# A change to a kernel

A Trainium2 kernel in raw Bass. Each change is traced through the code before it is run; then its result is given, and at the end why.

## The inputs

From the reference program:

~~~python
D_MODEL = 1024
BATCH = 1
SEQ = 512
DEPTH = 2
NSA_HEADS = 8
NSA_KV_HEADS = 2
NSA_GROUP = NSA_HEADS // NSA_KV_HEADS
HEAD_DIM = 64
ROPE_DIMS = HEAD_DIM // 4
ROPE_THETA = 500000.0
CMP_BLOCK = 32
CMP_STRIDE = 16
CMP_HIDDEN = 2 * HEAD_DIM
SLC_BLOCK = 64
SLC_TOPK = 16
WINDOW = 512
Q_BLOCK = 128
SLC_Q_CHUNK = 32
NSA_WIDTH = NSA_HEADS * HEAD_DIM
KV_WIDTH = NSA_KV_HEADS * HEAD_DIM
S5_WIDTH = 256
S5_GROUP_CH = 16
S5_GROUPS = S5_WIDTH // S5_GROUP_CH
S5_STATE = 64
N_BRANCHES = 2
N_EXPERT_GROUPS = 4
EXPERTS_PER_GROUP = 8
N_EXPERTS = N_EXPERT_GROUPS * EXPERTS_PER_GROUP
EXPERT_TOP_K = 2
EXPERT_FF = 512
MOE_BLOCK = 128
RMS_EPS = 1e-6
NEG_BIG = -1e30
IN_COLS = NSA_WIDTH + 6 * KV_WIDTH + 3 * NSA_HEADS + S5_WIDTH + N_BRANCHES * D_MODEL
kernel_name = 'hybrid_nsa_s5_hiermoe_trunk'
~~~

The reference program's inputs, by name, type and shape:

~~~text
x: float32 [1, 512, 1024]
positions: int32 [1, 512]
norm_mix: float32 [2, 1024]
norm_ffn: float32 [2, 1024]
w_in: float32 [2, 1024, 3608]
q_gain: float32 [2, 64]
k_gain: float32 [2, 64]
cmp_k_pos: float32 [2, 32, 64]
cmp_k_w1: float32 [2, 2048, 128]
cmp_k_w2: float32 [2, 128, 64]
cmp_v_pos: float32 [2, 32, 64]
cmp_v_w1: float32 [2, 2048, 128]
cmp_v_w2: float32 [2, 128, 64]
s5_a_re: float32 [2, 16, 64]
s5_a_im: float32 [2, 16, 64]
s5_log_dt: float32 [2, 16]
s5_b_re: float32 [2, 16, 64, 16]
s5_b_im: float32 [2, 16, 64, 16]
s5_c_re: float32 [2, 16, 16, 64]
s5_c_im: float32 [2, 16, 16, 64]
s5_d: float32 [2, 256]
s5_glu: float32 [2, 256, 512]
proj_nsa: float32 [2, 512, 1024]
proj_s5: float32 [2, 256, 1024]
w_out: float32 [2, 1024, 1024]
router_group: float32 [2, 1024, 4]
router_group_bias: float32 [2, 4]
router_expert: float32 [2, 1024, 32]
router_expert_bias: float32 [2, 32]
expert_gate: float32 [2, 32, 1024, 512]
expert_up: float32 [2, 32, 1024, 512]
expert_down: float32 [2, 32, 512, 1024]
~~~

## The kernel

This version passes the check below. Parts that the changes do not touch are left out, as marked.

~~~python
from contextlib import ExitStack
import itertools
import numpy as np
import concourse.bass as bass
from concourse import mybir
F32 = mybir.dt.float32
I32 = mybir.dt.int32
BF16 = mybir.dt.bfloat16
ALU = mybir.AluOpType
ACT = mybir.ActivationFunctionType
AX = mybir.AxisListType
P = 128
D = 1024
S = 512
NT = S // P
KD = D // P
DEPTH = 2
HEADS = 8
KVH = 2
GRP = HEADS // KVH
DH = 64
HALF = 8
NCMP = 31
CSTR = 16
CBLK = 32
NST = 8
# ... lines 27 to 29 left out
CH = 2 * SCH
NE = 32
FF = 512
KF = FF // P
CAP = 64
NROOT = 16
PAIRS = NE // 2
NR = 4 + NE
EPS = 1e-6
# ... lines 39 to 44 left out
PI_2 = float(np.float32(np.float64(int((TWO_PI - PI_1) * 2 ** 21)) / 2 ** 21))
PI_3 = float(np.float32(TWO_PI - PI_1 - PI_2))
# ... lines 47 to 49 left out
CHUNKS = ([("w_in", C_Q, KD, CW), ("w_in", C_Q + CW, KD, CW), ("w_in", C_KS, KD, CW), ("w_in", C_U, KD, CW),
           ("w_in", C_KC, KD, CW)]
          + [("w_in", C_GA + CW * (g // 2), KD, CW) for g in GATES[::2]]
          + [("proj_s5", 0, 2, D), ("proj_nsa", 0, 4, 512), ("proj_nsa", 512, 4, 512)])
NRING = 4
KEEP = (4, 3, 6, 1)
RING_AT = [0, 1, 2] + [3, 3] + [(c + 2) % NRING for c in range(5, len(CHUNKS))]
def chunk_before(c):
    return max((i for i in range(c) if RING_AT[i] == RING_AT[c]), default=None)
TOKS = [[("tok", c, t) for c in range(2, 6)] for t in range(NT)]
# ... lines 60 to 66 left out
FILL = [("gate", i) for i in GATES[:7]] + [("z", m) for m in range(4)] + [("gate", i) for i in GATES[7:]]
FIDX = {g: i for i, g in enumerate(FILL)}
FLEN = [KD if g[0] == "gate" else 2 for g in FILL]
FILLED = 7
# ... lines 71 to 76 stand in the diff
    ends = [sum(FLEN[FILLED:i + 1]) for i in range(len(FILL))]
    return [next((n for n, d in enumerate(at) if d >= e), len(at)) for e in ends]
FILL_STEP = fill_steps()
GATE_S5_AT = FILL_STEP[FIDX[("z", 3)]] // 2 + 1
def fills_ending(step):
    return [i for i in range(FILLED, len(FILL)) if FILL_STEP[i] == step]
# ... lines 83 to 89 left out
def trunk(nc, a, out):
    with ExitStack() as ctx:
        def sb(name, shape, dt=F32):
            return ctx.enter_context(nc.sbuf_tensor(name, shape, dt))
        sems = {"mix": [], "exp": []}
        def sem(name, part="mix"):
# ... lines 96 to 99 left out
        x = sb("x", [P, NT, D])
        h = sb("h", [P, NT, D])
        hT = sb("hT", [P, KD, S])
        raw = h
        mergedT = hT
        spare_slot = sb("spare_slot", [P, KD * FF])
# ... lines 106 to 115 left out
        slots = [spare_slot] + [view(k, KD * FF) for k in (114, 0, 16, 32, 48)] + [h.rearrange("p t d -> p (t d)")]
        slots += [view(k, KD * FF) for k in (64, 80)] + [hT.rearrange("p k s -> p (k s)")]
        NSLOT = len(slots)
        BODY = 8
        LOADS = 6 * BODY
        KINDS = ("gate", "up", "down")
        def uses(s):
            return len(range(s, LOADS, NSLOT))
        def last_load(s):
# ... lines 125 to 130 stand in the diff
        hid = view(104.25, FF)
        actT = view(106.25, KF, P)
        yslot = view(110, D)
        ytok = [slots[8 + t // 2].rearrange("p (t k d) -> p t k d", t=2, k=2)[:, t % 2] for t in (2, 3, 0, 1)]
        share = spare_slot[:, 0:NT * P].rearrange("p (t c) -> p t c", t=NT)
        share_b = spare_slot[:, NT * P:2 * NT * P].rearrange("p (t c) -> p t c", t=NT)
        shareT = spare_slot[:, 2 * NT * P:3 * NT * P].rearrange("p (t c) -> p t c", t=NT)
        ring = [view(8 * i, KD * CW) for i in range(NRING)]
# ... lines 139 to 141 left out
        w_last = view(64, KD, CW + 24)
# ... lines 143 to 162 left out
        sq = view(122, D)
        spare = spare_slot
        w_glu = spare[:, D:2 * D].rearrange("p (k n) -> p k n", k=2)
        bbt = spare[:, 2 * D:2 * D + 512].rearrange("p (i t c) -> p i t c", i=4, t=NST)
        sbm = spare[:, 2 * D + 512:2 * D + 768].rearrange("p (i t c) -> p i t c", i=2, t=NST)
        toep = spare[:, 0:D].rearrange("p (t i c) -> p t i c", t=NST, i=S5L)
# ... lines 169 to 182 left out
        before = h[:, 2, 0:P]
# ... lines 184 to 186 left out
        iota_i = h[:, 3, 0:P].bitcast(I32)
# ... lines 188 to 204 left out
        g_mix = sb("g_mix", [P, KD])
# ... lines 206 to 219 left out
        stat = sb("stat", [P, 3, 4])
# ... lines 221 to 230 left out
        table = sb("table", [P, 2, P], I32)
# ... lines 232 to 236 left out
        MAXR = S // CAP
        x_rows = nc.dram_tensor("x_rows", (S, D + NROOT), F32, kind="Internal").ap()
        y_rows = nc.dram_tensor("y_rows", (2 * S, D), F32, kind="Internal").ap()
        cnt = sb("cnt", [P, 13])
        rounds = sb("rounds", [P, 2], I32)
        bank = ctx.enter_context(nc.psum_tensor("bank", [P, 8, 512], F32))
# ... lines 243 to 249 left out
        mix_clear = sem("mix_clear", None)
        exp_clear = sem("exp_clear", None)
        pe_left = sem("pe_left", None)
        x_tile = [sem(f"x_tile{t}", None) for t in range(NT)]
# ... lines 254 to 259 left out
        gain_in = sem("gain_in")
        mix_in = sem("mix_in")
        head_in = sem("head_in")
        norm = {}
        for n in ("sums", "mean", "root", "h", "tr", "hT"):
            norm["mix", n] = sem(f"mix_{n}")
        for n in ("sums", "mean", "root", "rstd", "h"):
            norm["ffn", n] = sem(f"ffn_{n}")
# ... lines 268 to 320 left out
        y_near = sem("y_near", "exp")
# ... lines 322 to 325 left out
        slot_in = [sem(f"slot_in{i}", "exp") for i in range(NSLOT)]
        gate_free = sem("gate_free", "exp")
        up_free = sem("up_free", "exp")
        down_free = sem("down_free", "exp")
# ... lines 330 to 340 left out
        y_ready = sem("y_ready", "exp")
        y_out = sem("y_out", "exp")
        half_done = sem("half_done", "exp")
        comb_step = sem("comb_step", "exp")
        y_tok = [sem(f"y_tok{i}", "exp") for i in range(NT)]
        act_chain = sem("act_chain")
        dve_chain = sem("dve_chain")
        N_POOL = 21
        EMPTY = 4096
# ... lines 350 to 360 left out
        class Chain:
            def __init__(self, eng, s):
                self.eng, self.s, self.n = eng, s, 0
            def __call__(self, ins):
                ins.then_inc(self.s, 1)
                self.n += 1
                return self.n
            def sync(self, n=None):
                self.eng.wait_ge(self.s, self.n if n is None else n)
            def do(self, ins):
                self(ins)
                self.sync()
        def wait_reg(eng, s, value):
            eng.wait_ge(s, value)
            eng.sem_inc(tick, 1)
        def leave(eng, s):
            eng.drain().then_inc(s, 1)
        def enter(eng, s, l):
            wait_reg(eng, s, l + 1)
        def lay(name, l):
            ap = a[name]
            if len(ap.shape) == 2:
                return ap[bass.ds(l, 1), :].rearrange("o n -> (o n)")
            if len(ap.shape) == 3:
                return ap[bass.ds(l, 1), :, :].rearrange("o m n -> (o m) n")
            return ap[bass.ds(l, 1), :, :, :].rearrange("o g m n -> (o g) m n")
        block = ctx.enter_context(nc.Block())
        @block.gpsimd
        def _(pool):
            n = [0]
            def step(ins):
                ins.then_inc(pool_const, 1)
                n[0] += 1
            step(pool.iota(half_i, [[SCH, 2]], base=0, channel_multiplier=1))
            step(pool.memset(ident[:, :], 0.0))
            step(pool.memset(causal[:, :], 0.0))
            step(pool.memset(before[:, :], 1.0))
# ... lines 398 to 404 stand in the diff
            step(pool.affine_select(out=causal[:, :], in_=causal[:, :], compare_op=ALU.is_ge, fill=BIG,
                                    base=0, pattern=[[-1, P]], channel_multiplier=1))
            step(pool.affine_select(out=before[:, :], in_=before[:, :], compare_op=ALU.is_gt, fill=0.0,
                                    base=0, pattern=[[1, P]], channel_multiplier=-1))
            step(pool.affine_select(out=cmpmask[:, :, :], in_=cmpmask[:, :, :], compare_op=ALU.is_ge, fill=BIG,
                                    base=-(CBLK - 1), pattern=[[P, NT], [-CSTR, NCMP + 1]], channel_multiplier=1))
            step(pool.affine_select(out=some[:, :], in_=some[:, :], compare_op=ALU.is_ge, fill=0.0,
                                    base=-(CBLK - 1), pattern=[[0, 1]], channel_multiplier=1))
            step(pool.memset(ones_h[:, :], 1.0))
            step(pool.memset(qstat[:, :, :], 1.0))
            pool.wait_ge(pool_const, n[0])
            step(pool.tensor_copy(ident_h[:, :], ident[:, :]))
            step(pool.tensor_copy(causal_h[:, :], causal[:, :]))
            step(pool.tensor_copy(cmpmask_h[:, :, :], cmpmask[:, :, :]))
            step(pool.tensor_copy(before_h[:, :], before[:, :]))
            step(pool.tensor_copy(iota_f[:, :], iota_i))
            step(pool.tensor_copy(row_f[:, :, :], row_i))
            assert n[0] == N_POOL
            pool.sem_inc(mix_clear, 1)
            pool.sem_inc(exp_clear, 1)
            with pool.Fori(0, DEPTH) as l:
# ... lines 426 to 431 left out
                def gather(idx):
                    pool.indirect_dma_start(xrow, None, x_rows[:, :], bass.IndirectOffsetOnAxis(ap=idx, axis=0),
                                            bounds_check=S - 1, oob_is_err=False).then_inc(rows_in, 16)
                def scatter(idx):
                    pool.indirect_dma_start(y_rows[:, :], bass.IndirectOffsetOnAxis(ap=idx, axis=0), yslot, None,
# ... lines 437 to 439 left out
                gather(table[:, 1, 0:1])
# ... lines 441 to 443 left out
                for s in sems["mix"]:
                    pool.sem_clear(s)
                pool.sem_inc(mix_clear, 1)
                pool.wait_ge(y_blank, 32)
                pool.wait_ge(rounds_ready, 1)
                earlier = pool.value_load(rounds[0:1, 1:2], min_val=0, max_val=PAIRS * (MAXR - 1))
                with pool.Fori(0, earlier + (PAIRS - 2)) as it:
                    wait_reg(pool, xg_ready, it * 3 + 7)
                    pool.tensor_copy(slot_tok[:, :], table[:, 1, bass.ds(it + 2, 1)]).then_inc(slot_copied, 1)
                    wait_reg(pool, slot_copied, it + 1)
                    gather(slot_tok[:, :])
                    wait_reg(pool, y_ready, it * 2 + 4)
                    pool.tensor_copy(slot_row[:, :], table[:, 0, bass.ds(it, 1)]).then_inc(row_copied, 1)
                    wait_reg(pool, row_copied, it + 1)
                    scatter(slot_row[:, :])
                    wait_reg(pool, y_out, it * 16 + 16)
                    pool.sem_inc(yslot_free, 1)
                wait_reg(pool, y_ready, earlier * 2 + 2 * (PAIRS - 2) + 4)
                pool.tensor_copy(slot_row[:, :], table[:, 0, bass.ds(earlier + (PAIRS - 2), 1)]).then_inc(row_copied, 1)
                wait_reg(pool, row_copied, earlier + (PAIRS - 1))
                scatter(slot_row[:, :])
                wait_reg(pool, y_out, earlier * 16 + 16 * (PAIRS - 1))
                pool.sem_inc(yslot_free, 1)
                wait_reg(pool, rows_in, earlier * 16 + 16 * PAIRS)
# ... lines 468 to 473 left out
        def _(sp):
            sp.dma_start(x[:, 0, :], a["x"][0][0:P, :]).then_inc(x_tile[0], 16)
            with sp.Fori(0, DEPTH) as l:
                def small(s, dst, src):
                    sp.dma_start(dst, src, allow_slow_non_contiguous=True).then_inc(s, 16)
                def weights(c):
                    name, col, k, n = CHUNKS[c]
                    if chunk_before(c) is not None:
                        sp.wait_ge(*last_use(chunk_before(c)))
                    dst = ring[RING_AT[c]].rearrange("p (k n) -> p k n", k=k)
                    if name == "proj_nsa":
                        src = lay(name, l)[:, col:col + n].rearrange("(j g d) n -> j d g n", j=KVH, g=GRP)
                        for j in range(KVH):
                            for g in range(GRP):
                                sp.dma_start(dst[DH * j:DH * j + DH, g, :], src[j, :, g, :]).then_inc(ring_in[RING_AT[c]], 16)
                    else:
                        src = lay(name, l)[:, col:col + n].rearrange("(k p) n -> p k n", p=P)
                        sp.dma_start(dst, src).then_inc(ring_in[RING_AT[c]], 16)
                enter(sp, mix_clear, l)
                small(gain_in, g_mix[:, :], lay("norm_mix", l).rearrange("(k p) -> p k", p=P))
# ... lines 494 to 496 left out
                wait_reg(sp, pe_left, l + 1)
                sp.dma_start(w_last, lay("w_in", l)[:, C_KS + CW:C_KS + 2 * CW + 24].rearrange("(k p) n -> p k n", p=P))\
# ... lines 499 to 525 left out
                small(mix_in, w_glu, lay("s5_glu", l).rearrange("(k p) n -> p k n", p=P))
                enter(sp, exp_clear, l)
                rows = y_rows.rearrange("(s k) d -> s k d", k=2)
                for k in range(2):
# ... lines 530 to 542 stand in the diff
                    sp.dma_start(w_o[:, :, cols], lay("w_out", l)[:, cols].rearrange("(k p) n -> p k n", p=P))\
                      .then_inc(w_o_in[c], 16)
                sp.wait_ge(sT_ready, 2)
                for i in range(2):
                    load(i, 0)
                sp.wait_ge(merged, KD)
                for i in range(2, 7):
                    load(i, i // 6)
                sp.wait_ge(out_mm, 2 * NT)
                leave(sp, left_mix)
                sp.wait_ge(x_out, 32 * NT)
                load(7, 1)
                sp.wait_ge(rows_in, 16)
                for i in range(8, NSLOT):
                    load(i, 1)
# ... lines 558 to 579 stand in the diff
                sp.dma_start(out[0][P * t:P * t + P, :], x[:, t, :]).then_inc(out_sem, 16)
            sp.wait_ge(out_sem, 16 * NT)
        N_S5_IN = 16 * (2 + 2 + 2 + 2 + 1)
        def ring_count(c):
            return sum(16 * HEADS if CHUNKS[i][0] == "proj_nsa" else 16 for i in range(c + 1) if RING_AT[i] == RING_AT[c])
        @block.tensor
        def _(pe):
# ... lines 587 to 589 left out
            def turn(t):
                pe.wait_ge(norm["mix", "h"], t + 1)
                for q in range(2):
                    i = 2 * t + q
                    if i >= 4:
                        pe.wait_ge(norm["mix", "hT"], i - 3)
                    for k in range(4):
                        m = pe.transpose(bank[:, 4 + i % 4, P * k:P * k + P],
                                         h[:, t, P * (4 * q + k):P * (4 * q + k) + P], ident[:, :])
                    m.then_inc(norm["mix", "tr"], 1)
            def mm(dst, pairs):
                for i, (w, m) in enumerate(pairs):
                    r = pe.matmul(dst, w, m, start=(i == 0), stop=(i == len(pairs) - 1))
                return r
            filled = [0, 0]
            def fill(n):
                for _ in range(n):
# ... lines 607 to 609 left out
                    kind, m = FILL[i]
                    if k == 0 and i:
                        pe.wait_ge(fill_evac, i)
                    if kind == "gate":
                        w = chunk(5 + GATES.index(m) // 2)
                        lhs, rhs = w[:, k, P * (m % 2):P * (m % 2) + P], hT[:, k, :]
# ... lines 616 to 618 left out
                    last = k == FLEN[i] - 1
# ... lines 620 to 623 left out
            def group(g):
# ... lines 625 to 628 left out
                kind = g[0]
                if kind == "tok" and g[1] == 2:
                    pe.wait_ge(norm["mix", "hT"], 2 * g[2] + 2)
# ... lines 632 to 680 left out
            def s5_step(g):
                kind = g[0]
# ... lines 683 to 717 left out
                else:
                    pe.wait_ge(states_ready, 2)
                    for k in range(2):
                        for i in range(S5L):
                            cols = slice(S5J * i, S5J * i + S5J)
# ... lines 723 to 732 left out
            def scores(n):
# ... lines 734 to 736 left out
                for i in range(4):
# ... lines 738 to 740 left out
                    rows = slice(DH * j, DH * j + DH)
# ... lines 742 to 820 left out
            def prefix(t):
                pe.wait_ge(member_ready, t + 1)
                dst = bank[:, 6 + t % 2, 64:64 + NE]
# ... lines 824 to 840 left out
            def project_out_and_route():
                pe.wait_ge(merged, KD)
                for t in range(NT):
# ... lines 844 to 851 left out
                    out_part(t, 0, 6, KD)
# ... lines 853 to 855 left out
                    if t == NT - 1:
                        out_part(t, 1, 3, 5)
                        turn_x(t, 0)
                        out_part(t, 1, 5, KD - 1)
                        logits(t, 0)
                        out_part(t, 1, KD - 1, KD)
                    else:
                        out_part(t, 1, 3, KD)
# ... lines 864 to 873 left out
            def experts():
                pe.wait_ge(rounds_ready, 1)
                nb = pe.value_load(rounds[0:1, 0:1], min_val=1, max_val=MAXR)
                earlier = pe.value_load(rounds[0:1, 1:2], min_val=0, max_val=PAIRS * (MAXR - 1))
                def turn_rows():
                    for k in range(KD):
                        r = pe.transpose(bank[:, k // 4, P * (k % 4):P * (k % 4) + P],
# ... lines 881 to 905 stand in the diff
                            r = pe.transpose(bank[:, 7, P * t:P * t + P], share[:, t, :], ident[:, :])
                        r.then_inc(shares_turned, 1)
                    else:
                        wait_reg(pe, rows_in, it * 16 + 32)
                        turn_rows()
                    wait_reg(pe, act_ready, it + 1)
                    for f in range(KF):
# ... lines 913 to 924 stand in the diff
                keep_at_work(KEEP[3])
                with pe.Fori(0, nb * (PAIRS // BODY) - 1) as q:
                    for pp in range(BODY):
                        pair(pp, q * BODY, False)
# ... lines 929 to 952 stand in the diff
                group(("u", 0))
                group(("u", 1))
                s5_step(("s5c", 0))
                for c in range(2, 6):
                    group(("tok", c, 2))
                s5_step(("s5l", 0))
                group(("kc", 0))
                group(("vc", 0))
                s5_step(("s5k", 0))
                for c in range(2, 6):
                    group(("tok", c, 3))
                s5_step(("s5v", 0))
                for t in range(NT):
                    group(("tq", t))
                    group(("tk", t))
                group(("hid", 0))
                group(("cmp", 0))
                group(("cmp", 1))
                s5_step(("s5y", 0))
                assert filled == [FILLED, 0]
                group(("tkc", 0))
# ... lines 974 to 988 left out
                enter(pe, exp_clear, l)
# ... lines 990 to 993 left out
        def _(act):
            def square(l, t):
                act.wait_ge(x_tile[t], 16 * (l + 1))
                if t:
                    act.wait_ge(norm["mix", "sums"], t)
                act.activation(squares, x[:, t, :], ACT.Square, accum_out=stat[:, 0, t:t + 1])\
                   .then_inc(norm["mix", "sums"], 1)
            def root(t):
                act.wait_ge(norm["mix", "mean"], t + 1)
                act.activation(stat[:, 2, t:t + 1], stat[:, 1, t:t + 1], ACT.Sqrt).then_inc(norm["mix", "root"], 1)
            def ffn_square(t, c):
                act.wait_ge(x_mixed, 2 * t + c + 1)
                act.activation(junk, x[:, t, 512 * c:512 * c + 512], ACT.Square, accum_out=halves[:, c, t:t + 1])\
                   .then_inc(norm["ffn", "sums"], 1)
            def ffn_norm(t):
# ... lines 1009 to 1015 left out
                act.wait_ge(norm["ffn", "sums"], 2 * t + 1)
                ffn_square(t, 1)
                act.dma_start(x_rows[P * t:P * t + P, 0:D], x[:, t, :]).then_inc(x_out, 16)
                act.wait_ge(norm["ffn", "mean"], t + 1)
                act.activation(stat[:, 2, t:t + 1], stat[:, 1, t:t + 1], ACT.Sqrt).then_inc(norm["ffn", "root"], 1)
                act.wait_ge(norm["ffn", "rstd"], t + 1)
                act.dma_start(x_rows[P * t:P * t + P, D:D + NROOT], row_root[:, t, :]).then_inc(x_out, 16)
            def evac(g):
# ... lines 1024 to 1026 left out
                kind = g[0]
# ... lines 1028 to 1032 left out
                elif kind in ("kc", "vc"):
                    o = 1 if kind == "vc" else 0
                    for hh in range(KVH):
                        rows = slice(DH * hh, DH * hh + DH)
# ... lines 1037 to 1058 left out
            def qk_roots(t):
                cols = slice(16 * t, 16 * t + 16) if t < NT else slice(64, 66)
                act.wait_ge(qk_mean, t + 1)
                act.activation(qstat[:, 2, cols], qstat[:, 1, cols], ACT.Sqrt).then_inc(qk_root, 1)
            def evac_fill(i):
                act.wait_ge(fill_done, i + 1)
                kind, m = FILL[i]
# ... lines 1066 to 1099 left out
            for t in range(1, NT):
                act.dma_start(x[:, t, :], a["x"][0][P * t:P * t + P, :]).then_inc(x_tile[t], 16)
            act.wait_ge(dve_const, N_DVE_CONST)
            act.dma_start(pos_i[:, 0:NT], a["positions"][0].rearrange("(t p) -> p t", p=P),
                          allow_slow_non_contiguous=True).then_inc(x_in, 16)
            act.dma_start(pos_i[0:NCMP, NT:NT + 1],
                          a["positions"][0, CBLK - 1:S].rearrange("(c o) -> c o", o=1)[0:(NCMP - 1) * CSTR + 1:CSTR, :],
                          allow_slow_non_contiguous=True).then_inc(x_in, 16)
# ... lines 1108 to 1124 stand in the diff
                    act.wait_ge(rope_angle, 2)
                    act.activation(sint[:, :, :], ang, ACT.Sin).then_inc(rope_done, 1)
                    act.activation(cost[:, :, :], angc, ACT.Sin).then_inc(rope_done, 1)
                act.wait_ge(s5_in, N_S5_IN)
# ... lines 1129 to 1182 left out
                enter(act, exp_clear, l)
# ... lines 1184 to 1189 left out
                leave(act, left_mix)
                act.wait_ge(rounds_ready, 1)
                nb = act.value_load(rounds[0:1, 0:1], min_val=1, max_val=MAXR)
# ... lines 1193 to 1199 stand in the diff
                    wait_reg(act, half_done, it + 1)
                    wait_reg(act, yslot_free, it + 1)
                    act.activation(yslot[:, 0:512], bank[:, 4, :], ACT.Copy).then_inc(y_ready, 1)
                    wait_reg(act, down_free, it + 1)
                    act.activation(yslot[:, 512:1024], bank[:, 5, :], ACT.Copy).then_inc(y_ready, 1)
                leave(act, left_exp)
        @block.vector
        def _(dve):
            TT, TS, STT = dve.tensor_tensor, dve.tensor_scalar, dve.scalar_tensor_tensor
            def bc(ap, n):
                shape = list(ap.shape)
                return ap.unsqueeze(len(shape)).broadcast_to(shape + [n])
# ... lines 1212 to 1214 left out
            def reduce_angle(link, src, k, sin_in, cos_in, last):
                link.do(TS(k, src, 1.0 / TWO_PI, ROUND, ALU.mult, ALU.add))
                link.do(TS(k, k, ROUND, None, ALU.subtract))
                link.do(STT(sin_in, k, -PI_1, src, ALU.mult, ALU.add))
# ... lines 1219 to 1221 left out
                link.do(TS(k, cos_in, float(np.pi), TWO_PI, ALU.is_gt, ALU.mult))
                link.do(TT(cos_in, cos_in, k, ALU.subtract))
                TS(cos_in, cos_in, PI_MAX, -PI_MAX, ALU.min, ALU.max).then_inc(last, 1)
                TS(sin_in, sin_in, PI_MAX, -PI_MAX, ALU.min, ALU.max).then_inc(last, 1)
# ... lines 1226 to 1228 left out
            for i in range(HALF):
                m = dve.memset(invf[:, i:i + 1], float(inv[i]))
            m.then_inc(dve_const, 1)
            for i in range(NE):
                m = dve.memset(desc[:, i:i + 1], float(NE - i))
            m.then_inc(dve_const, 1)
            for i in range(8):
                m = dve.memset(thr[:, i:i + 1], float(CAP * (i + 1)))
# ... lines 1237 to 1239 left out
            link0 = Chain(dve, sem("rope_chain", None))
            def angles():
                link0.do(TS(half_i, half_i, SCH, SCH, ALU.bitwise_and, ALU.bitwise_xor))
                link0.do(dve.tensor_copy(of_half[:, :], half_i))
                link0.do(TS(of_half[:, :], of_half[:, :], 1.0 / SCH, None, ALU.mult))
                dve.wait_ge(x_in, 32)
                link0.do(dve.tensor_copy(posf, pos_i))
# ... lines 1247 to 1277 stand in the diff
                for g in range(2):
                    TS(scm[:, :, :, DH * g:DH * g + DH], c_rows, of_half[:, g:g + 1], None, ALU.mult).then_inc(c_placed, 1)
                do(TS(v(LRE), sa[:, 0, :], -1e-4, None, ALU.min))
# ... lines 1281 to 1291 left out
                do(dve.reciprocal(v(DEN), v(DEN)))
# ... lines 1293 to 1301 left out
                for i, (f, m) in enumerate(((FRE, 0), (FIM, 1), (FRE, 1), (FIM, 0))):
                    do(TT(bbt[:, i, :, :], bc(v(f), SCH), sbm[:, m, :, :], ALU.mult))
                for i, op in ((0, ALU.subtract), (1, ALU.add)):
                    for g in range(2):
                        rows = slice(DH * g, DH * g + DH)
                        link(TT(bbw[rows, i, :, SCH * g:SCH * g + SCH], bbt[rows, 2 * i, :, :], bbt[rows, 2 * i + 1, :, :], op))
# ... lines 1308 to 1340 left out
                def sums_qk(t):
                    if t < NT:
                        rows, cols, width, src = slice(0, P), slice(16 * t, 16 * t + 16), D, raw[:, t, :]
                        dve.wait_ge(pj_evac, GIDX[("tok", 5, t)] + 1)
                    else:
                        rows, cols, width, src = slice(0, NCMP), slice(64, 66), P, kcraw[0:NCMP, :]
# ... lines 1347 to 1350 left out
                    TS(qstat[:, 1, cols], qstat[:, 0, cols], 1.0 / DH, EPS, ALU.mult, ALU.add).then_inc(qk_mean, 1)
# ... lines 1352 to 1439 left out
                for i in range(S5L):
                    for b in range(i, S5L):
                        d = b - i
                        dst = toep[CH * (S5L - 1 - i):CH * (S5L - i), :, b, :]
                        src = bank[CH * d:CH * d + CH, S5B, 0:NST * CH].rearrange("p (t c) -> p t c", t=NST)
# ... lines 1445 to 1535 left out
                def mix_in_x(t, c):
                    dve.wait_ge(out_mm, 2 * t + c + 1)
                    xv = x[:, t, 512 * c:512 * c + 512]
                    STT(xv, bank[:, c, :], 0.5, xv, ALU.mult, ALU.add).then_inc(x_mixed, 1)
                def rstd(t):
                    dve.wait_ge(norm["ffn", "sums"], 2 * t + 2)
                    do(TT(stat[:, 1, t:t + 1], halves[:, 0, t:t + 1], halves[:, 1, t:t + 1], ALU.add))
                    TS(stat[:, 1, t:t + 1], stat[:, 1, t:t + 1], 1.0 / D, EPS, ALU.mult, ALU.add).then_inc(norm["ffn", "mean"], 1)
                    dve.wait_ge(norm["ffn", "root"], t + 1)
                    dve.reciprocal(row_root[:, t, :], stat[:, 2, t:t + 1].broadcast_to([P, NROOT])).then_inc(norm["ffn", "rstd"], 1)
                    dve.wait_ge(norm["ffn", "rstd"], t + 1)
                def choose(t):
# ... lines 1548 to 1558 left out
                    for k in range(2):
                        first = place[:, FIRST, t, k:k + 1]
# ... lines 1561 to 1565 left out
                def assign(t):
# ... lines 1567 to 1571 left out
                    do(TS(pl(H64), pl(T0_), -float(CAP), float(CAP * NE), ALU.mult, ALU.add))
# ... lines 1573 to 1575 left out
                    for k in range(2):
                        link(TT(rt[:, 4 + k, :], rt[:, 2 + k, :], bank[:, 6 + t % 2, 64:64 + NE], ALU.mult))
                    link.sync()
                    do(dve.tensor_reduce(pl(RANK), rt[:, 4:6, :], AX.X, ALU.add))
                    do(TS(pl(T0_), pl(RANK), -(CAP - 1) / 2, 1.0 / CAP, ALU.add, ALU.mult))
                    do(TS(pl(T0_), pl(T0_), ROUND, None, ALU.add))
                    do(TS(pl(ROUND_), pl(T0_), ROUND, None, ALU.subtract))
                    link(STT(pl(A_), pl(ROUND_), float(PAIRS), pl(PAIR), ALU.mult, ALU.add))
                    do(STT(pl(T1_), pl(ROUND_), -float(CAP), pl(RANK), ALU.mult, ALU.add))
# ... lines 1585 to 1591 left out
                enter(dve, exp_clear, l)
                dve.wait_ge(route_in, N_ROUTE_IN)
                do(TT(w_r[:, :, :], w_r[:, :, :], bc(g_route[:, :], NR), ALU.mult))
# ... lines 1595 to 1601 left out
                        assign(t - 1)
                    mix_in_x(t, 1)
                rstd(NT - 1)
                choose(NT - 1)
# ... lines 1606 to 1612 stand in the diff
                link(TS(cnt[:, 10:11], cnt[:, 9:10], 1.0, None, ALU.add))
                link(TS(cnt[:, 12:13], cnt[:, 9:10], float(PAIRS), float(PAIRS - 1), ALU.mult, ALU.add))
                do(TS(cnt[:, 11:12], cnt[:, 9:10], float(PAIRS), None, ALU.mult))
                dve.sem_inc(xg_ready, 1)
# ... lines 1617 to 1625 left out
                do(dve.reciprocal(V(1), V(1)))
                do(TS(V(4), V(7), 1.0, None, ALU.add))
                do(dve.reciprocal(V(4), V(4)))
# ... lines 1629 to 1635 left out
                earlier = dve.value_load(rounds[0:1, 1:2], min_val=0, max_val=PAIRS * (MAXR - 1))
                def root_rows():
                    dve.tensor_copy(slot_root, xrow[:, D:D + 1]).then_inc(xg_ready, 1)
                def gain_rows(q):
                    TT(xg[:, 4 * q:4 * q + 4, :], bank[:, q, :].rearrange("p (k c) -> p k c", k=4),
                       bc(g_ffn[:, 4 * q:4 * q + 4], P), ALU.mult).then_inc(xg_ready, 1)
                for q in range(2):
                    dve.wait_ge(xt_done, q + 1)
                    if q == 0:
                        root_rows()
# ... lines 1646 to 1652 stand in the diff
                    for q in range(2):
                        wait_reg(dve, xt_done, it * 2 + (q + 3))
                        if q == 0:
                            wait_reg(dve, act_ready, it + 1)
                            root_rows()
                        gain_rows(q)
                late = Chain(dve, exp_chain)
                wait_reg(dve, down_free, earlier + (PAIRS - 1))
                for t in range(NT):
                    for k, dst in enumerate((share, share_b)):
                        late(TS(dst[:, t, :], iota_f[:, :], place[:, B_, t, k:k + 1], w_near[:, t, k:k + 1],
                                ALU.is_equal, ALU.mult))
                late.sync()
                late.do(TT(share, share, share_b, ALU.add))
                dve.sem_inc(shares_ready, 1)
# ... lines 1668 to 1688 stand in the diff
        'router_expert', 'router_expert_bias', 'expert_gate', 'expert_up', 'expert_down']
def kernel(**inputs):
    import numpy as _np
# ... lines 1692 to 1696 left out
    for name in _INS:
        v = _np.ascontiguousarray(inputs[name])
        if name.startswith("expert_"):
            v = v.reshape(v.shape[0] * v.shape[1], v.shape[2], v.shape[3])
        arrays[f"in_{name}"] = v
        aps[name] = nc.dram_tensor(f"in_{name}", v.shape, _mybir.dt.from_np(v.dtype), kind="ExternalInput").ap()
    out = nc.dram_tensor("out_0", (1, 512, 1024), _mybir.dt.float32, kind="ExternalOutput").ap()
# ... lines 1704 to 1706 left out
~~~

## The check

Each version is built for the chip and then run in the instruction-level simulator with its race detector on. The run must end, and the outputs must be finite and agree with the reference within bounds. A version can fail by a data race, a semaphore race, a deadlock, NaN or inf, wrong values, a read of memory that it has not written, or a refusal by the build. The simulator fills memory that was never written with NaN and refuses most reads of bytes that still belong to an earlier tile. The race detector takes semaphore waits and drains, with what follows from them, as order. Queue order serves between TensorE's matmuls and transposes, except in the row-tile case below; on another engine it does not order a compute instruction's write after an earlier compute instruction's read, whatever the distance. It also counts as data races, when nothing orders them, two engines on one PSUM bank and 32-partition quadrant, reads included; two matmuls from different row tiles of one tiling mode into one bank and quadrant; and two Pool instructions in which different Q7 cores both read or both write the same 16 partitions, the cores being counted from each operand's start partition. A wait on an engine's compute instruction covers its earlier compute instructions. Most reads of SBUF or PSUM bytes last written under another tensor's name are refused, padding included.

## Change 1, to the kernel above

~~~diff
--- before.py
+++ after.py
@@ -71,6 +71,7 @@
 CMPB, SLC, WIN = range(3)
 UNITS = [(qt, gp, br) for qt in range(NT) for gp in range(GRP // 2) for br in range(3)]
 FILL_AT = [5, 4, 3, 2]
+NEAR = [(0, 0), (1, 0), (0, 1), (1, 1), (2, 0), (2, 1), (3, 0), (3, 1)]
 def fill_steps():
     at = itertools.accumulate(x for u in UNITS for x in (FILL_AT[u[0]] - 1, 1))
     at = list(at)
@@ -125,6 +126,10 @@
             return s + NSLOT * (uses(s) - 1)
         def slot_of(i):
             return slots[i % LOADS % NSLOT].rearrange("p (k n) -> p k n", k=KF if KINDS[i % 6 // 2] == "down" else KD)
+        def by_halves(i, last):
+            return i < 2 or (last and i >= LOADS - 4)
+        def half_of(i):
+            return slot_of(i).rearrange("p (e k) n -> p e k n", e=2)
         squares = view(100, D)
         xg = view(96, KD, 2 * CAP)
         xrow = view(100, D + NROOT)
@@ -398,7 +403,7 @@
             step(pool.memset(cmpmask[:, :, :], 0.0))
             step(pool.memset(some[:, :], 1.0))
             step(pool.iota(row_i, [[2 * P, NT], [1, 2]], base=-EMPTY, channel_multiplier=2))
-            step(pool.iota(iota_i, [[1, P]], base=0, channel_multiplier=0))
+            step(pool.iota(iota_i, [[32, 4], [1, 8], [8, 4]], base=0, channel_multiplier=0))
             pool.wait_ge(pool_const, n[0])
             step(pool.affine_select(out=ident[:, :], in_=ident[:, :], compare_op=ALU.not_equal, fill=1.0,
                                     base=0, pattern=[[-1, P]], channel_multiplier=1))
@@ -530,13 +535,18 @@
                     sp.dma_start(rows[:, k, :], a["x"][0]).then_inc(y_blank, 16)
                 for c in range(5, len(CHUNKS)):
                     weights(c)
-                def load(i, pair):
-                    kind = KINDS[i % 6 // 2]
-                    src = a["expert_" + kind][bass.ds(l * NE + 2 * pair + i % 2, 1), :, :]
-                    sp.dma_start(slot_of(i), src.rearrange("o (p k) n -> p (o k) n", p=P))\
-                      .then_inc(slot_in[i % LOADS % NSLOT], 16)
+                def load(i, pair, last=False):
+                    w = a["expert_" + KINDS[i % 6 // 2]]
+                    if by_halves(i % LOADS, last):
+                        n = KD * FF // 2
+                        src = w[bass.ds(l * NE + 2 * pair, 2), :, :].rearrange("o (p k) n -> p o (k n)", p=P)
+                        d = sp.dma_start(half_of(i).rearrange("p e k n -> p e (k n)"), src[:, :, n * (i % 2):n * (i % 2) + n])
+                    else:
+                        src = w[bass.ds(l * NE + 2 * pair + i % 2, 1), :, :]
+                        d = sp.dma_start(slot_of(i), src.rearrange("o (p k) n -> p (o k) n", p=P))
+                    d.then_inc(slot_in[i % LOADS % NSLOT], 16)
                 def freed(i):
-                    return {"gate": gate_free, "up": up_free, "down": down_free}[KINDS[i % 6 // 2]]
+                    return {"gate": gate_free, "up": up_free}[KINDS[i % 6 // 2]]
                 sp.wait_ge(o_evac, 8)
                 for c in range(2):
                     cols = slice(512 * c, 512 * c + 512)
@@ -558,22 +568,26 @@
                 sp.wait_ge(rounds_ready, 1)
                 nb = sp.value_load(rounds[0:1, 0:1], min_val=1, max_val=MAXR)
                 earlier = sp.value_load(rounds[0:1, 1:2], min_val=0, max_val=PAIRS * (MAXR - 1))
-                def refill(j, base, pair):
+                def refill(j, base, pair, last=False):
                     i = j % LOADS
                     prev = last_load(i) if j >= LOADS else j - NSLOT
-                    wait_reg(sp, freed(prev), base + (prev // 6 + 1))
-                    load(i, pair)
+                    if KINDS[prev % 6 // 2] == "down":
+                        wait_reg(sp, down_free, base + (prev // 6 + 1))
+                    else:
+                        done = prev % 2 + 1 if by_halves(prev, last) else 2
+                        wait_reg(sp, freed(prev), base * 2 + (prev // 6 * 2 + done))
+                    load(i, pair, last)
                 with sp.Fori(0, nb * (PAIRS // BODY) - 1) as q:
                     for j in range(NSLOT, LOADS + NSLOT):
                         refill(j, q * BODY, (q * BODY + j // 6) % PAIRS)
                 for j in range(NSLOT, LOADS):
-                    refill(j, earlier + (PAIRS - BODY), PAIRS - BODY + j // 6)
-                wait_reg(sp, up_free, earlier + (PAIRS - 1))
+                    refill(j, earlier + (PAIRS - BODY), PAIRS - BODY + j // 6, True)
+                wait_reg(sp, up_free, earlier * 2 + 2 * (PAIRS - 1))
                 wait_reg(sp, y_out, earlier * 16 + 16 * (PAIRS - 1))
                 for t in range(NT):
                     sp.dma_start(ytok[t], y_rows[2 * P * t:2 * P * t + 2 * P, :].rearrange("(p k) d -> p k d", k=2))\
                       .then_inc(y_tok[t], 16)
-                wait_reg(sp, gate_free, earlier + PAIRS)
+                wait_reg(sp, gate_free, earlier * 2 + 2 * PAIRS)
                 leave(sp, left_exp)
             for t in range(NT):
                 sp.wait_ge(x_tile[t], 16 * (DEPTH + 1))
@@ -881,25 +895,32 @@
                                          xrow[:, k:D:KD], ident[:, :])
                         if k % 4 == 3:
                             r.then_inc(xt_done, 1)
-                def both(dst, moving, first, cols, n, second_half=None):
-                    for k in range(n):
+                def both(dst, moving, first, cols, n, half=None, second_half=None):
+                    for k in range(n) if half is None else range(n // 2 * half, n // 2 * half + n // 2):
                         if k == n // 2 and second_half is not None:
                             wait_reg(pe, xg_ready, second_half)
                         for e in range(2):
-                            r = pe.matmul(dst[CAP * e:CAP * e + CAP, :], moving[:, k, CAP * e:CAP * e + CAP],
-                                          slot_of(first + e)[:, k, cols], start=(k == 0), stop=(k == n - 1))
+                            w = slot_of(first + e)[:, k, cols] if half is None else half_of(first + half)[:, e, k % (n // 2), cols]
+                            r = pe.matmul(dst[CAP * e:CAP * e + CAP, :], moving[:, k, CAP * e:CAP * e + CAP], w,
+                                          start=(k == 0), stop=(k == n - 1))
                     return r
                 def pair(pp, base, last):
                     it = base + pp
-                    def landed(first):
-                        for i in (first, first + 1):
+                    def landed(*loads):
+                        for i in loads:
                             s = i % NSLOT
                             wait_reg(pe, slot_in[s], base * (16 * uses(s) // BODY) + 16 * (i // NSLOT + 1))
+                    def matrix(dst, first, free, second_half=None):
+                        if by_halves(first, last):
+                            for half in range(2):
+                                landed(first + half)
+                                both(dst, xg, first, slice(0, FF), KD, half, second_half).then_inc(free, 1)
+                        else:
+                            landed(first, first + 1)
+                            both(dst, xg, first, slice(0, FF), KD, None, second_half).then_inc(free, 2)
                     wait_reg(pe, xg_ready, it * 3 + 3)
-                    landed(6 * pp)
-                    both(bank[:, 2, :], xg, 6 * pp, slice(0, FF), KD, it * 3 + 4).then_inc(gate_free, 1)
-                    landed(6 * pp + 2)
-                    both(bank[:, 3, :], xg, 6 * pp + 2, slice(0, FF), KD).then_inc(up_free, 1)
+                    matrix(bank[:, 2, :], 6 * pp, gate_free, it * 3 + 4)
+                    matrix(bank[:, 3, :], 6 * pp + 2, up_free)
                     if last:
                         pe.wait_ge(shares_ready, 1)
                         for t in range(NT):
@@ -913,12 +934,14 @@
                         r = pe.transpose(bank[:, 6, P * f:P * f + P], hid[:, f:FF:KF], ident[:, :])
                     r.then_inc(at_done, 1)
                     wait_reg(pe, at_ready, it + 1)
-                    landed(6 * pp + 4)
-                    for half in range(2):
-                        wait_reg(pe, y_ready, it * 2 + (1 + half))
-                        r = both(bank[:, 4 + half, :], actT, 6 * pp + 4, slice(512 * half, 512 * half + 512), KF)
-                        if half == 0:
-                            r.then_inc(half_done, 1)
+                    for rows in range(2) if last else (None,):
+                        landed(*((6 * pp + 4, 6 * pp + 5) if rows is None else (6 * pp + 4 + rows,)))
+                        for half in range(2):
+                            if rows != 1:
+                                wait_reg(pe, y_ready, it * 2 + (1 + half))
+                            r = both(bank[:, 4 + half, :], actT, 6 * pp + 4, slice(512 * half, 512 * half + 512), KF, rows)
+                            if half == 0 and rows != 0:
+                                r.then_inc(half_done, 1)
                     r.then_inc(down_free, 1)
                 pe.wait_ge(rows_in, 16)
                 turn_rows()
@@ -929,24 +952,19 @@
                 for pp in range(BODY):
                     pair(pp, earlier + (PAIRS - BODY), pp == BODY - 1)
                 pe.wait_ge(shares_copied, 1)
-                for half in range(2):
-                    wait_reg(pe, y_ready, earlier * 2 + (2 * PAIRS + 1 + half))
-                    for t in range(NT):
-                        pe.matmul(bank[:, (2 * t + 4 + half) % 8, :], shareT[:, t, :], yslot[:, 512 * half:512 * half + 512],
-                                  start=True, stop=True).then_inc(y_near, 1)
+                for t, half in NEAR:
+                    if t == 0:
+                        wait_reg(pe, y_ready, earlier * 2 + (2 * PAIRS + 1 + half))
+                    pe.matmul(bank[:, (2 * t + 4 + half) % 8, :], shareT[:, t, :], yslot[:, 512 * half:512 * half + 512],
+                              start=True, stop=True).then_inc(y_near, 1)
             pe.wait_ge(pool_const, N_POOL)
             pe.wait_ge(dve_const, N_DVE_CONST)
             pe.sem_inc(pe_left, 1)
             with pe.Fori(0, DEPTH) as l:
                 enter(pe, mix_clear, l)
-                turn(0)
-                turn(1)
-                group(("tok", 2, 0))
-                turn(2)
-                group(("tok", 3, 0))
-                turn(3)
-                group(("tok", 4, 0))
-                group(("tok", 5, 0))
+                for t in range(NT):
+                    turn(t)
+                    group(("tok", 2 + t, 0))
                 for c in range(2, 6):
                     group(("tok", c, 1))
                 pe.wait_ge(norm["mix", "hT"], 2 * NT)
@@ -1108,17 +1126,9 @@
             for l in range(DEPTH):
                 enter(act, mix_clear, l)
                 act.activation(hb[:, 0:1], some[:, :], ACT.Sqrt)
-                if l == 0:
-                    for t in range(NT):
-                        square(l, t)
-                        root(t)
-                else:
-                    for t in range(NT - 1):
-                        square(l, t)
-                    root(0)
-                    square(l, NT - 1)
-                    for t in range(1, NT):
-                        root(t)
+                for t in range(NT):
+                    square(l, t)
+                    root(t)
                 for g in TOKS[0]:
                     evac(g)
                 if l == 0:
@@ -1193,7 +1203,7 @@
                 act.sem_inc(y_ready, 2)
                 act.sem_inc(yslot_free, 1)
                 with act.Fori(0, nb * PAIRS) as it:
-                    wait_reg(act, gate_free, it + 1)
+                    wait_reg(act, gate_free, it * 2 + 2)
                     act.activation(hid, bank[:, 2, :], ACT.Silu, scale=slot_root).then_inc(silu_done, 1)
                     wait_reg(act, at_done, it + 1)
                     act.activation(actT.rearrange("p a b -> p (a b)"), bank[:, 6, :], ACT.Copy).then_inc(at_ready, 1)
@@ -1247,31 +1257,30 @@
                 link0.do(TT(ang, bc(posf, HALF), mid(invf[:, :], 5), ALU.mult))
                 link0.do(dve.tensor_copy(cost[:, :, :], ang))
                 reduce_angle(link0, cost[:, :, :], angk, ang, angc, rope_angle)
+            def scale_tile(t):
+                col = slice(t, t + 1)
+                dve.wait_ge(norm["mix", "sums"], t + 1)
+                TS(stat[:, 1, col], stat[:, 0, col], 1.0 / D, EPS, ALU.mult, ALU.add).then_inc(norm["mix", "mean"], 1)
+                dve.wait_ge(norm["mix", "root"], t + 1)
+                link.do(dve.reciprocal(stat[:, 0, col], stat[:, 2, col]))
+                TS(h[:, t, :], x[:, t, :], stat[:, 0, col], None, ALU.mult).then_inc(norm["mix", "h"], 1)
+            def copy_turned(t):
+                if t == 0:
+                    dve.wait_ge(gain_in, 16)
+                for i in range(2 * t, 2 * t + 2):
+                    q = i % 2
+                    dve.wait_ge(norm["mix", "tr"], i + 1)
+                    TT(hT[:, 4 * q:4 * q + 4, P * t:P * t + P], bank[:, 4 + i % 4, :].rearrange("p (k t) -> p k t", k=4),
+                       bc(g_mix[:, 4 * q:4 * q + 4], P), ALU.mult).then_inc(norm["mix", "hT"], 1)
             for l in range(DEPTH):
-                enter(dve, mix_clear, l)
-                link = Chain(dve, dve_chain)
+                if l == 0:
+                    enter(dve, mix_clear, l)
+                    link = Chain(dve, dve_chain)
+                    for t in range(NT):
+                        scale_tile(t)
+                        copy_turned(t)
+                    angles()
                 do = link.do
-                def normalise():
-                    for t in range(NT + 1):
-                        if t < NT:
-                            col = slice(t, t + 1)
-                            dve.wait_ge(norm["mix", "sums"], t + 1)
-                            TS(stat[:, 1, col], stat[:, 0, col], 1.0 / D, EPS, ALU.mult, ALU.add).then_inc(norm["mix", "mean"], 1)
-                            dve.wait_ge(norm["mix", "root"], t + 1)
-                            do(dve.reciprocal(stat[:, 0, col], stat[:, 2, col]))
-                            TS(h[:, t, :], x[:, t, :], stat[:, 0, col], None, ALU.mult).then_inc(norm["mix", "h"], 1)
-                        if t == 1:
-                            dve.wait_ge(gain_in, 16)
-                        if t:
-                            for i in range(2 * t - 2, 2 * t):
-                                q = i % 2
-                                dve.wait_ge(norm["mix", "tr"], i + 1)
-                                TT(hT[:, 4 * q:4 * q + 4, P * (t - 1):P * t],
-                                   bank[:, 4 + i % 4, :].rearrange("p (k t) -> p k t", k=4),
-                                   bc(g_mix[:, 4 * q:4 * q + 4], P), ALU.mult).then_inc(norm["mix", "hT"], 1)
-                normalise()
-                if l == 0:
-                    angles()
                 v = lambda i: s5v[:, i, :]
                 DT, LD, SIN, COSI, MAG, SN, CS, LRE, T0, T1, T2, DEN, FRE, FIM, ANG, KK = range(16)
                 dve.wait_ge(s5_in, N_S5_IN)
@@ -1606,7 +1615,8 @@
                 assign(NT - 1)
                 do(dve.tensor_reduce(cnt[:, 8:9], bank[:, 6 + (NT - 1) % 2, 96:96 + NE], AX.X, ALU.max))
                 dve.wait_ge(table_mm, NT)
-                do(TS(table[:, 0, :], bank[:, 2, 0:P], float(EMPTY), None, ALU.add))
+                do(TS(table[:, 0, :].rearrange("p (h w v) -> p h w v", h=4, w=4),
+                      bank[:, 2, 0:P].rearrange("p (h v w) -> p h w v", h=4, w=4), float(EMPTY), None, ALU.add))
                 TS(table[:, 1, :], table[:, 0, :], 1, None, ALU.logical_shift_right).then_inc(table_ready, 1)
                 do(TS(cnt[:, 0:8], thr[:, :], cnt[:, 8:9], None, ALU.is_lt))
                 do(dve.tensor_reduce(cnt[:, 9:10], cnt[:, 0:8], AX.X, ALU.add))
@@ -1646,7 +1656,7 @@
                     gain_rows(q)
                 def gated(it):
                     wait_reg(dve, silu_done, it + 1)
-                    wait_reg(dve, up_free, it + 1)
+                    wait_reg(dve, up_free, it * 2 + 2)
                     STT(hid, bank[:, 3, :], slot_root, hid, ALU.mult, ALU.mult).then_inc(act_ready, 1)
                 with dve.Fori(0, earlier + (PAIRS - 1)) as it:
                     gated(it)
@@ -1668,21 +1678,40 @@
                 gated(earlier + (PAIRS - 1))
                 dve.wait_ge(shares_turned, 1)
                 dve.tensor_copy(shareT.rearrange("p t c -> p (t c)"), bank[:, 7, :]).then_inc(shares_copied, 1)
-                for t in range(NT):
+                def add_far(t):
                     dve.wait_ge(y_tok[t], 16)
                     for k in range(2):
                         if k:
                             dve.wait_ge(comb_step, 2 * t + 1)
                         STT(x[:, t, :], ytok[t][:, k, :], w_far[:, t, k:k + 1], x[:, t, :], ALU.mult, ALU.add)\
                             .then_inc(comb_step, 1)
-                dve.wait_ge(comb_step, 2 * NT)
-                for t in range(NT):
-                    for half in range(2):
-                        dve.wait_ge(y_near, NT * half + t + 1)
-                        xv = x[:, t, 512 * half:512 * half + 512]
-                        r = TT(xv, xv, bank[:, (2 * t + 4 + half) % 8, :], ALU.add)
-                    r.then_inc(x_tile[t], 16)
+                def add_near(t):
+                    dve.wait_ge(comb_step, 2 * t + 2)
+                    dve.wait_ge(y_near, NEAR.index((t, 1)) + 1)
+                    b = (2 * t + 4) % 8
+                    TT(x[:, t, :], x[:, t, :], bank[:, b:b + 2, :].rearrange("p b n -> p (b n)"), ALU.add).then_inc(x_tile[t], 16)
+                add_far(0)
+                add_far(1)
+                add_near(0)
+                add_far(2)
+                if l + 1 < DEPTH:
+                    enter(dve, mix_clear, l + 1)
+                    link = Chain(dve, dve_chain)
+                    scale_tile(0)
+                add_near(1)
+                if l + 1 < DEPTH:
+                    copy_turned(0)
+                add_far(3)
+                add_near(2)
+                if l + 1 < DEPTH:
+                    scale_tile(1)
+                add_near(3)
                 leave(dve, left_exp)
+                if l + 1 < DEPTH:
+                    copy_turned(1)
+                    for t in range(2, NT):
+                        scale_tile(t)
+                        copy_turned(t)
 _INS = ['x', 'positions', 'norm_mix', 'norm_ffn', 'w_in', 'q_gain', 'k_gain', 'cmp_k_pos', 'cmp_k_w1', 'cmp_k_w2',
         'cmp_v_pos', 'cmp_v_w1', 'cmp_v_w2', 's5_a_re', 's5_a_im', 's5_log_dt', 's5_b_re', 's5_b_im', 's5_c_re',
         's5_c_im', 's5_d', 's5_glu', 'proj_nsa', 'proj_s5', 'w_out', 'router_group', 'router_group_bias',
~~~

### Trace

1. Hunks in order.
- `NEAR`: order of the eight share matmuls.
- `by_halves`/`half_of`: two-expert half loads in slots.
- `iota_i`: a three-level pattern.
- `load`/`refill`: half loads; `gate_free` and `up_free` now count 2 per pair.
- PE `both`, `matrix`, `landed` and the split last down product: banks 2 to 5.
- PE near loop: banks 4 to 7 and 0 to 3, `y_near`.
- PE mix start: `turn(t)` alternates with `group(("tok", 2 + t, 0))`.
- ScalarE squares and roots alternate in both layers.
- VectorE: `scale_tile`/`copy_turned`, part of them moved into the previous layer's tail.
- Table columns are permuted; `add_far`/`add_near` replace two loops.

2. Does the iota permutation cancel? Position 32a+4b+c holds 32a+b+8c. The table copy reads bank column 32h+4v+w and writes 32h+8w+v, which is the value at that position, so pair columns are restored. If slot rows are permuted by the same `iota_f`, `share` compares `B_` against that vector too, so rows of `yslot` and `shareT` agree. Each 32-block stays whole, hence experts keep rows 0-63 and 64-127. The one-hot lines are left out. The operand is one partition dim plus three, one PSUM input.

3. Half loads. For gate, load 0 takes elements 0:2048 of `(k n)`, i.e. k=0..3 of both experts, into slot 0 as e,k,n = 2,4,512. PE reads `half_of(first + half)[:, e, k % 4, cols]` for k=0..3, then load 1 for k=4..7. For down, KF=4: loads 46 and 47 hold k=0,1 and k=2,3 with n=1024, matching `k % 2`. The destination view is 4096 floats, the slot's size. Loader and reader agree: loads 0,1 always; 44 to 47 only in the tail, where `last` is true for pp=7.

4. Free counts. Pair 0: half 0 brings `gate_free` to 1, half 1 to 2; a whole pair adds 2 at once. j=10 has prev=0, done=1; j=11 has prev=1, done=2. j=48 has prev=40, down of pair 6, and waits `down_free` at base+7. In the tail j=47 has prev=37 (37%6=1, gate of pair 6), done=2, so base*2+14: that is the seventh pair, correct. ScalarE and VectorE wait `it * 2 + 2`. The ytok loads wait `up_free` at earlier*2+30; slots 8 and 9 last hold loads 38 and 39, up of pair 6. That closes.

5. Accumulation in the last pair. Rows 0: bank 4 with k=0,1, bank 5 with k=0,1; then rows 1: both with k=2,3. Start is at k==0 only, per expert on quadrants 0-1 and 2-3, and no other start touches those banks between. `half_done` rises after bank 4 with rows=1, `down_free` after bank 5. With gate halves, half 1 begins at k=4 and takes the `xg_ready` wait it*3+4.

6. Near products. Banks (2t+4+half)%8: t=0 gives 4,5; t=1 gives 6,7; t=2 gives 0,1; t=3 gives 2,3. `y_near` order gives thresholds 3, 4, 6, 8 for t=0..3, each covering both halves. Bank 7 is written after `shares_copied`; bank 5 after the second `y_ready`. The two-bank read in `add_near` is one PSUM input of 1024 elements, matching x.

7. The moved normalisation on h and hT. h is slot 6, load 46, read by PE in the last down product. `scale_tile(0)` follows `add_near(0)`, which waited `y_near` 3, later on PE, so h is free. hT is slot 9, holding ytok[0] and ytok[1]; `copy_turned(0)` follows `add_near(1)`, which waited `comb_step` 4, past both reads. ytok[2], ytok[3] lie in slot 8, not hT. The new `Chain` starts at 0 after `enter(dve, mix_clear, l + 1)`, so its counts restart on cleared semaphores.

8. Does the interleaving deadlock? `scale_tile(0)` needs ScalarE's square, which needs `x_tile[0]` at 32, given by `add_near(0)`. `copy_turned(0)` needs PE `turn(0)`, which needs h at 1, and `gain_in` from SP. Neither visible chain needs `add_near(2)`. Later, `scale_tile(3)` needs `copy_turned(2)`, which needs `turn(2)`, issued before `group(("tok", 4, 0))`. No cycle appears.

9. Are PSUM banks free for PE's new mix start in layer 1? `turn(0)` writes banks 4 and 5 after h at 1; that increment follows `add_near(0)` on VectorE, so those reads are covered. `turn(1)` writes 6 and 7 after h at 2, past `add_near(1)`. Those close.

10. `group(("tok", 2, 0))` now stands directly after `turn(0)`. Its visible wait is `norm["mix", "hT"], 2 * g[2] + 2`, value 2, raised by `copy_turned(0)`. Which bank does it write? That line is left out, but the choice is bounded: ScalarE drains it only after `root(3)`, while `turn(1)`, `turn(2)` and `turn(3)` write banks 6,7,4,5,6,7 before then without waiting for that drain. Its result survives only in banks 0 to 3.

11. Who still reads banks 0 to 3? VectorE's order is `add_near(1)`, `copy_turned(0)`, `add_far(3)`, `add_near(2)` (banks 0,1), `scale_tile(1)`, `add_near(3)` (banks 2,3). Both reads come after the increment that releases PE. `add_far(3)` also waits on `y_tok[3]`, a DMA, so the gap can be long. PE's next wait on VectorE is in `turn(1)`, after the group. Before the change this group came after all near additions, since every h increment followed them. So in layer 1 a matmul into one of banks 0-3 is unordered with `add_near(2)` or `add_near(3)`, whichever bank it is. The token group covers 128 rows, so quadrants coincide. The Trainium skill's PSUM page says two engines on one bank and quadrant need a semaphore guard, even for differing addresses.

12. Could an unseen wait close it? The opening lines of `group` and the weight loads are left out. A weight wait would order PE after SP, and the printed SP path waits on `pe_left` and PE counts, not on the near additions. Nothing printed orders it.

13. Weighing: half loads, counts, permutation and the h/hT reuse close. The forecast is a PSUM race at the turn into the second layer, between the first token projection and the remaining near additions. Wrong values in x could follow, but the unordered access should be met first. The doubt left is an omitted wait.

Verdict before the run: it fails with a data race (chance of passing: 17 in 100).

### Result

The version failed with a data race.

~~~text
PsumBankConflict: PSUM bank conflict (core 0): DVE READ(bank) and the earlier PE WRITE(bank) both use PSUM bank 0, partitions 0-31, and nothing orders them: the earlier instruction is PE instruction #2212 and engine DVE is only synchronized with PE instructions through #2209.
Prior Instruction I-1300 :  PE Matmult out=[dt.float32@bank_set:[[4096, 128], [1, 256]]] in=[dt.float32@arena_set+512:[[33280, 128], [1, 256]], dt.float32@hT_set+1024:[[4096, 128], [1, 128]]] start_tensor_calc=False stop_tensor_calc=False tile_size=(128, 128) tile_position=(0, 0) 
Current Instruction I-7704 : DVE TensorTensor out=[dt.float32@x_set+2048:[[4096, 128], [1, 1024]]] in=[dt.float32@x_set+2048:[[4096, 128], [1, 1024]], dt.float32@bank_set:[[4096, 128], [1, 1024]]] op=AluOpType.add  update:S[x_tile2]+=16
~~~

## Trying a fix

Step 11 found this. The Prior line, PE matmul I-1300 into bank 0, is `group(("tok", 2, 0))`; the Current line, DVE I-7704 writing `x_set+2048`, is `add_near(2)`. PE must wait for `x_tile[3]`, which also covers `add_near(3)` in banks 2 and 3.

~~~diff
--- before.py
+++ after.py
@@ -965,4 +965,6 @@
                 for t in range(NT):
                     turn(t)
+                    if t == 0:
+                        wait_reg(pe, x_tile[NT - 1], l * 16 + 16)
                     group(("tok", 2 + t, 0))
                 for c in range(2, 6):
~~~

In layer 1 the wait asks for 32: 16 from the load and 16 from `add_near(3)`, which VectorE issues after `add_near(2)`. `turn(0)` comes before the wait, so `copy_turned(0)` can finish; `scale_tile(1)` needs only ScalarE, so no cycle forms. In layer 0 the load alone supplies 16. `x_tile` is never cleared, and later increments follow the wait. The remaining risk is a second-layer fault that the first stop hid. Chance of passing: 85 in 100.

The patched version passed the check.

The pass confirms that the wait closes the bank 0 race and does not deadlock; it was not run on a chip. It orders more than the message needs. For the reported conflict, "PE must wait for `x_tile[3]`" is too strong: `x_tile[2]` at the same count covers `add_near(2)`. The group and `turn(1)` now also sit behind `add_near(3)`, an overlap given up. Placing the group after `turn(1)` would also order it after `add_near(2)`, since `h` at 2 follows that addition. Neither choice orders `group(("tok", 3, 0))` after `add_near(3)`: it stands before `turn(2)`, and `h` at 2 comes before that addition. Its bank is chosen in left-out lines, so the print does not settle whether either choice would be enough; the wait on `x_tile[3]` covers that group too.

The lines that choose the bank of `group(("tok", 2, 0))` are left out as well. The message supports the match: `hT_set+1024` with 128 columns is the first token tile at `k` = 2, and the groups after `turn(1)` already follow `add_near(2)`.

## Why change 1 failed

The rule is that accesses of two engines to one bank and quadrant must be ordered, as the message and the skill's PSUM page have it. Before the change, VectorE issued every near addition ahead of the next layer's first `h` increment, so the wait in `turn(0)` covered them all.

By that page an overlap on the chip raises `PSUM_COLLISION` and spoils reads; a PE write that lands first also destroys the near sum. Not run on a chip.

The trace in hindsight. The forecast before the run was right. Steps 10 and 11 decided it. One clause of step 10 is false: `turn(3)` does not write before `root(3)`, because it waits for `h` at 4, and `scale_tile(3)` raises that only after `root(3)`. The bound stands without it, since `turn(1)` and `turn(2)` already overwrite banks 4 to 7 before `root(3)`. Step 10 bounded the unprinted bank as "only in banks 0 to 3"; the message gives bank 0. Step 12's doubt about a hidden wait is settled: VectorE's read and the PE write are unordered. Step 2 rested on left-out one-hot lines ("If slot rows are permuted"), and steps 10 to 12 on the unseen opening of `group`. The patched version keeps the half loads, the permuted table and the counts, which supports steps 2 to 5 in the simulator.

To carry over. When the tail of one layer is interleaved with the head of the next, list for each PSUM bank and quadrant the last accesses of the tail and the exact increment that releases the next access by another engine, and check that this increment is ordered after them. Where one engine makes both the access and the increment, the access must be issued no later than the instruction that carries the increment.
